# A change to a kernel

A Trainium2 kernel in raw Bass. Each change is traced through the code before it is run; then its result is given, and at the end why.

## The inputs

From the reference program:

~~~python
D_MODEL = 1024
BATCH = 1
SEQ = 512
DEPTH = 2
N_HEADS_A = 8
HEAD_DIM_A = 64
WIDTH_A = N_HEADS_A * HEAD_DIM_A
DILATED_PATTERNS = ((128, 1), (512, 4), (2048, 16))
N_POOL_GROUPS = 4
POOL_WINDOWS = (2, 4, 8, 16)
WIDTH_B = D_MODEL // 2
POOL_GROUP_DIM = WIDTH_B // N_POOL_GROUPS
MIX_WIDTH_EVEN = WIDTH_A + WIDTH_B
IN_WIDTH_EVEN = 3 * WIDTH_A + WIDTH_B
REL_BUCKETS = 32
REL_MAX_DISTANCE = 2048
N_HEADS_C = 4
INNER_C = 2 * D_MODEL
HEAD_DIM_C = INNER_C // N_HEADS_C
CONV_WIDTH = 4
QKV_BLOCK = 4
MLSTM_CHUNK = 64
D_FF = 256 * ((8 * D_MODEL // 3 + 255) // 256)
FFN_RESIDUAL = 0.5
RMS_EPS = 1e-6
N_EVEN = (DEPTH + 1) // 2
N_ODD = DEPTH // 2
kernel_name = 'hybrid_dilated_pool_mlstm_macaron'
~~~

The reference program's inputs, by name, type and shape:

~~~text
x: float32 [1, 512, 1024]
rel_bias: float32 [32, 8]
norm_gains: float32 [2, 3, 1024]
ffn_w_gate: float32 [2, 2, 1024, 2816]
ffn_w_up: float32 [2, 2, 1024, 2816]
ffn_w_down: float32 [2, 2, 2816, 1024]
ev_w_in: float32 [1, 1024, 2048]
ev_q_gain: float32 [1, 64]
ev_k_gain: float32 [1, 64]
ev_pool_w: float32 [1, 4, 128, 128]
ev_pool_scale: float32 [1, 512]
ev_w_out: float32 [1, 1024, 1024]
od_w_in: float32 [1, 1024, 4096]
od_conv_w: float32 [1, 4, 2048]
od_conv_b: float32 [1, 2048]
od_wq: float32 [1, 512, 4, 4]
od_wk: float32 [1, 512, 4, 4]
od_wv: float32 [1, 512, 4, 4]
od_w_gates: float32 [1, 6144, 8]
od_b_gates: float32 [1, 8]
od_skip: float32 [1, 2048]
od_out_gain: float32 [1, 2048]
od_w_out: float32 [1, 2048, 1024]
~~~

## The kernel

This version passes the check below. Parts that the changes do not touch are left out, as marked.

~~~python
import math
from contextlib import ExitStack
import numpy as np
import concourse.bass as bass
from concourse import mybir
F32 = mybir.dt.float32
F32R = mybir.dt.float32r
ACT = mybir.ActivationFunctionType
ALU = mybir.AluOpType
P = 128
T = 512
DM = 1024
KX = DM // P
NFFN = 4
FF = 2816
FT = FF // P
SLOTS = 4
KMAX = 8
EPS = 1e-6
HA, EA = 8, 64
# ... lines 21 to 29 left out
CT = INNER // P
HT_ = CT // HC
# ... lines 32 to 38 left out
PLAIN = (5, 4, 3, 3)
# ... lines 40 to 44 left out
TH_ = T // 2
GATE_UNIT = 8
WARM = 12
SPREAD = (4, 0, 5, 1, 6, 2, 7, 3)
C_NORM, C_CONV, C_CONVB, C_SKIP, C_GAIN, C_PSC, C_QG, C_KG, C_BG = 0, 48, 112, 128, 144, 160, 164, 165, 166
NPAR = 167
K_ID, K_ONE, K_HS, K_MASK, K_FIX, K_SEL, K_ROW = 0, 128, 256, 384, 416, 480, 516
# ... lines 52 to 108 left out
def trunk(nc, xT, par_d, cst_d, hot_d, relb_d, w3_d, wgr_d, poolw_d, pick_d, gu_d, down_d, down2_d, ein_d, eout_d,
          oin_d, oout_d, skew_d, out_d):
    ctx = ExitStack()
    with ctx:
        def sb(name, shape, dt=F32):
            return ctx.enter_context(nc.sbuf_tensor(name, shape, dt))
        def sem(name):
            return ctx.enter_context(nc.semaphore(name))
# ... lines 117 to 120 left out
        CST = sb("CST", [P, NCST])
        W3 = sb("W3", [P, 5, CT, 4])
        WP = sb("WP", [P, 2 * CT, 2 * HC])
# ... lines 124 to 129 left out
        def region(name, nbytes):
            base = nc.sbuf_base
            sb(name, [P, nbytes // 4])
            return base
        TB = T * 4
# ... lines 135 to 141 stand in the diff
        SB = KMAX * P * 4
        RING = at("RING", [P, 2 * SLOTS * KMAX * P], ring0, 0)
        RAW = [RING[:, 2 * s * KMAX * P:(2 * s + 1) * KMAX * P] for s in range(SLOTS)]
# ... lines 145 to 152 stand in the diff
        HOT = at("HOT", [P, BW], hr0, 6 * TB)
        HOTR = at("HOTR", [P, BW], hr0, 6 * TB, F32R)
        RELB = at("RELB", [P, HA], hr0, 15 * TB // 2)
        QK = at("QK", [P, 8, T], e0, 0)
        SQB = at("SQB", [P, 8, T], e0, 8 * TB)
        V = SQB
        G = at("G", [P, HA, T], e0, 16 * TB)
        U = at("U", [P, NG, PAD + T], e0, 24 * TB)
        WSUM = at("WSUM", [P, 2, PAD + T], e0, 24 * TB + NG * (PAD + T) * 4)
        POOLW = at("POOLW", [P, NG, P], e0, 31 * TB)
        ROWH = at("ROWH", [P, T], tmp0, 5 * TB, F32R)
        ROWL = at("ROWL", [P, T], tmp0, 6 * TB, F32R)
        PICK = at("PICK", [P, 8 * P], e0, 32 * TB)
        PICKR = at("PICKR", [P, 8 * P], e0, 32 * TB, F32R)
        WGR = at("WGR", [P, 3, CT, 4, 2 * HC], e0, 29 * TB)
        XM = at("XM", [P, CT, T], e0, 0)
        XC = at("XC", [P, CT, T], e0, CT * TB)
        MEM = at("MEM", [P, 2, T], e0, 2 * CT * TB, F32R)
        BD0 = at("BD0", [P, 3, HT_, P], tmp0, 5 * TB)
        YH = at("YH", [P, CT, T], e0, 0, F32R)
        YL = at("YL", [P, CT, T], e0, CT * TB, F32R)
        SZ = at("SZ", [P, CT, T], hr0, 0)
        Q = at("Q", [P, HT_, T], xr0, 0)
        AM = at("AM", [P, HT_, P], xr0, 4 * TB)
        AM0 = at("AM0", [P, HT_, P], tmp0, 2 * TB)
        PO = [0] + [sum(T - P * i for i in range(j)) for j in range(1, TT + 1)]
        PTL = at("PTL", [P, PO[TT]], xr0, 5 * TB, F32R)
        PTH = at("PTH", [P, PO[TT]], xr0, 8 * TB, F32R)
        VH = at("VH", [P, CT, T], e0, 0, F32R)
        VL = at("VL", [P, HT_, T], ring0, 6 * SB, F32R)
        BD = at("BD", [P, 3, HT_, P], xr0, 12 * TB)
        SQX = at("SQX", [P, T], xr0, 15 * TB)
# ... lines 185 to 197 stand in the diff
        PAIR = [RING[:, 4 * b * KMAX * P:4 * (b + 1) * KMAX * P] for b in range(2)]
        SQH = at("SQH", [P, T], tmp0, 2 * TB, F32R)
        SQL = at("SQL", [P, T], tmp0, 3 * TB, F32R)
# ... lines 201 to 206 left out
        PS = [BANKS[:, b, :] for b in range(8)]
        AUX = PS[4]
        x_in = [sem(f"x_in{m}") for m in range(KX)]
        half_in = [sem(f"half_in{j}") for j in range(2)]
        warm_ready, start_hi, start_lo = sem("warm_ready"), sem("start_hi"), sem("start_lo")
        par_in, cst_in, hot_in, skew_out, skew_in, prep_in, out_done = (
            sem(n) for n in ("par_in", "cst_in", "hot_in", "skew_out", "skew_in", "prep_in", "out_done"))
        weights_in = [sem(f"weights_in{s}") for s in range(SLOTS)]
        hi_ready, lo_ready, unit_done = sem("hi_ready"), sem("lo_ready"), sem("unit_done")
        bank_free = sem("bank_free")
        silu_ready, sr_ready, hh_ready, hl_ready = (sem(n) for n in ("silu_ready", "sr_ready", "hh_ready", "hl_ready"))
        xh_ready, xl_ready, sqt_ready, sq_ready = (sem(n) for n in ("xh_ready", "xl_ready", "sqt_ready", "sq_ready"))
        sq_hi, sq_lo = sem("sq_hi"), sem("sq_lo")
        norm_sum, std_ready, rstd_ready = sem("norm_sum"), sem("std_ready"), sem("rstd_ready")
        small_ready = sem("small_ready")
        bias_ready, bias_sum, bias_staged = sem("bias_ready"), sem("bias_sum"), sem("bias_staged")
        row_hi, row_lo, pick_ready, half_done, half_free = (
            sem(n) for n in ("row_hi", "row_lo", "pick_ready", "half_done", "half_free"))
        mem_clear = sem("mem_clear")
        qk_sq, qk_rows, row_std, row_rstd, qk_bcast, qk_normed = (
            sem(n) for n in ("qk_sq", "qk_rows", "row_std", "row_rstd", "qk_bcast", "qk_normed"))
        v_turned, v_ready = sem("v_turned"), sem("v_ready")
        s_done, s_shift, p_exp, p_inv, p_ready, pt_done, pt_ready, pv_done = (
            sem(n) for n in ("s_done", "s_shift", "p_exp", "p_inv", "p_ready", "pt_done", "pt_ready", "pv_done"))
        attn_hi, attn_lo, diff_ready, pool_mm, pool_hi, pool_lo = (
            sem(n) for n in ("attn_hi", "attn_lo", "diff_ready", "pool_mm", "pool_hi", "pool_lo"))
        tap0, conv_step, xc_ready, sz_ready, prep_ready = (
            sem(n) for n in ("tap0", "conv_step", "xc_ready", "sz_ready", "prep_ready"))
        gate_sum, gate_rows, fg_rows, fg_abs, log_rows = (
            sem(n) for n in ("gate_sum", "gate_rows", "fg_rows", "fg_abs", "log_rows"))
        a_rows, m_rows, mem_hi, mem_lo, sel_ready, a_turned, acol_ready = (
            sem(n) for n in ("a_rows", "m_rows", "mem_hi", "mem_lo", "sel_ready", "a_turned", "acol_ready"))
        bd_ready, item_done = sem("bd_ready"), sem("item_done")
        item_read = [sem(f"item_read{b}") for b in range(3)]
        wt_exp, wt_ready = sem("wt_exp"), sem("wt_ready")
        vh_ready, pth_ready, ptl_ready = sem("vh_ready"), sem("pth_ready"), sem("ptl_ready")
        num_done, den_abs, num_sq, ssq_step, tstd_ready, num_read = (
            sem(n) for n in ("num_done", "den_abs", "num_sq", "ssq_step", "tstd_ready", "num_read"))
        column_sum, factor_ready, den_ready = sem("column_sum"), sem("factor_ready"), sem("den_ready")
# ... lines 246 to 252 stand in the diff
        pair_in, pair_sum = ([sem(f"{n}{b}") for b in range(2)] for n in ("pair_in", "pair_sum"))
        late_in = [sem(f"late_in{s}") for s in range(SLOTS)]
        early_in, early_hi, early_lo, early_done, early_half, early_free = (
            sem(n) for n in ("early_in", "early_hi", "early_lo", "early_done", "early_half", "early_free"))
        vector_step, scalar_step, pool_step = sem("vector_step"), sem("scalar_step"), sem("pool_step")
# ... lines 258 to 271 left out
        SPREAD_BANK = (4, 5, 6, 7, 5, 4, 6, 7)
# ... lines 273 to 280 left out
        def block_banks(p):
            return 2 * (p % 2), 2 * (p % 2) + 1
        def plain_bank(f, n):
            return n + 1 if f < 2 and 4 <= n < 7 else n % 4
        def block_count(f, p):
            return sum(FT - PLAIN[i] for i in range(f)) + p - PLAIN[f]
# ... lines 287 to 293 left out
        def has_early(f, p):
            return p != ALONE[f] and 0 <= early_index(f, p) < EARLY
        def leads(f, p):
            return has_early(f, p) and (p == PLAIN[f] or not has_early(f, p - 1))
        def early_pairs(f):
            return [p for p in range(FT) if has_early(f, p)]
        def early_tiles(f, p):
            c, first = early_index(f, p) // 4, FT - LATE[f] - 12
# ... lines 302 to 312 left out
        NU = 2 * FT
        block = ctx.enter_context(nc.Block())
        @block.sync
        def _(sp):
            def load(q, j, src):
                sp.wait_ge(unit_done, 4 * q + j - 3)
                sp.dma_start(RAW[j][:, 0:src.shape[1]], src).then_inc(weights_in[j], 16)
            def load_half(q, j, src, first):
                sp.wait_ge(unit_done, 4 * q + j - 3)
                sp.dma_start(RAW[j][:].rearrange("p (m c) -> p m c", m=2),
                             src[:, :, first:first + 4 * P].rearrange("m p c -> p m c")).then_inc(weights_in[j], 16)
            def load_pair(f, p):
                b = p % 2
                sp.dma_start(ASR[:, b, 0, :], gu_d[f, 2 * p + 1, :, 0:4 * P]).then_inc(pair_in[b], 16)
                sp.dma_start(ASR[:, b, 1, :], gu_d[f, 2 * p, :, 4 * P:8 * P]).then_inc(pair_in[b], 16)
# ... lines 328 to 334 stand in the diff
                def load_early(p):
                    e = early_count(f, p)
                    if p == PLAIN[f]:
                        sp.wait_ge(unit_done, base + 4)
                    if e:
                        sp.wait_ge(early_done, e)
                    m, tiles = 2 * (early_index(f, p) % 4), early_tiles(f, p)
                    for third in early_pieces(f, p):
                        ks = [k for k in tiles if k // 8 == third]
                        first, n, at_ = ks[0] % 8 * P, len(ks) * P, (ks[0] - tiles[0]) * P
                        sp.dma_start(DRAW[:].rearrange("p (m c) -> p m c", m=2)[:, :, at_:at_ + n],
                                     down_d[f, 8 * third + m:8 * third + m + 2, :, first:first + n]
                                     .rearrange("m p c -> p m c")).then_inc(early_in, 16)
                plain = 2 * PLAIN[f]
# ... lines 349 to 355 stand in the diff
                    if n == plain + 1:
                        load_early(PLAIN[f])
                    elif n % 2 and p == ALONE[f]:
                        load_early(p + 1)
                    elif n % 2 and has_early(f, p) and not leads(f, p):
                        load_early(p)
                for m in range(KX):
                    n, tile = NU + m, PAIRED[m]
                    extra = LATE[f] - 6
                    sp.wait_ge(unit_done, base + n - 3)
                    if extra:
                        sp.dma_start(RAW[n % 4][:, 0:P], down_d[f, 8 + tile, :, 7 * P:8 * P]).then_inc(late_in[n % 4], 16)
                    sp.dma_start(RAW[n % 4][:, extra * P:LATE[f] * P], down2_d[f, tile]).then_inc(weights_in[n % 4], 16)
                if f == 0:
                    sp.wait_ge(early_done, EARLY)
                    for side in range(2):
                        rows = slice(P // 2 * side, P // 2 * side + P // 2)
                        sp.dma_start(RELB[rows, :], relb_d[0:P // 2]).then_inc(hot_in, 16)
                        sp.dma_start(HOT[rows, :], hot_d[0:P // 2]).then_inc(hot_in, 16)
                    sp.dma_start(PICK[:], pick_d).then_inc(prep_in, 16)
                    sp.dma_start(POOLW[:], poolw_d).then_inc(prep_in, 16)
                if f == 2:
                    sp.dma_start(WGR[:].rearrange("p a c o n -> p (a c o n)"), wgr_d).then_inc(prep_in, 16)
# ... lines 379 to 382 left out
            def projection(q0, n, src, after):
                with sp.Fori(1, n) as i:
# ... lines 385 to 446 left out
        def _(pe):
            def unit(q, j, kt, hi, lo, order=None, ready=None, bank=None):
                bank = j if bank is None else bank
# ... lines 450 to 452 left out
            def products(j, bank, order, n0, n1, hi, lo, ready=None):
                for n in range(n0, n1):
# ... lines 455 to 460 left out
                    last = pe.matmul(PS[bank][:], LO[j][:, c], hi(k), start=False, stop=(n == len(order) - 1))
# ... lines 462 to 498 left out
            def norm(r):
                one = SELR[:, HC:HC + 1].to_broadcast([P, P])
# ... lines 501 to 505 left out
            def bias_part(n):
# ... lines 507 to 509 left out
                if n >= 4:
                    pe.wait_ge(bias_staged, n - 3)
                h, (z0, z1) = n // 2, ((0, T), (T, BW))[n % 2]
                pe.matmul(PS[4 + n % 4][:, 0:z1 - z0], RB[:, h:h + 1].to_broadcast([P, P]),
# ... lines 514 to 538 stand in the diff
                    pe.wait_ge(bank_free, n + 2)
# ... lines 540 to 557 stand in the diff
                    e, tiles = early_count(f, p), early_tiles(f, p)
                    pe.wait_ge(early_lo, e + 1)
                    pe.wait_ge(hl_ready, 22 * f + tiles[-1] + 1)
                    if p == PLAIN[f]:
                        pe.wait_ge(bank_free, base + 2 * p + 3)
                    for half in range(2):
                        if e:
                            pe.wait_ge(early_free, 2 * e - 1 + half)
                        for k, h in enumerate(tiles):
                            col = slice((4 * half + k) * P, (4 * half + k) * P + P)
                            bank = PS[6 + half][:]
                            pe.matmul(bank, DHI[:, col], HH[:, h % 8, :], start=(k == 0), stop=False)
                            pe.matmul(bank, DHI[:, col], HL[:, h % 8, :], start=False, stop=False)
                            last = pe.matmul(bank, DLO[:, col], HH[:, h % 8, :], start=False, stop=(h == tiles[-1]))
                        last.then_inc(early_done if half else early_half, 1)
                kt = LATE[f]
                def hh(k):
                    return HH[:, (FT - kt + k) % 8, :]
                def hl(k):
                    return HL[:, (FT - kt + k) % 8, :]
# ... lines 578 to 609 left out
            def even_mixer():
# ... lines 611 to 619 left out
                def square_rows():
                    pe.wait_ge(bias_staged, 2 * HA)
                    for n, m in enumerate((0, 1, 4, 5, 2, 3, 6, 7)):
                        pe.wait_ge(qk_sq, m + 1 if n < 4 else max(m, 5) + 1)
                        group = 32 * (SPREAD.index(m) % 4)
                        last = pe.matmul(PS[5][group:group + 32, :], CST[:, K_HS + 16 * m:K_HS + 16 * m + 32],
                                         SQB[:, m, :], start=(n < 4), stop=(n >= 4))
                    last.then_inc(qk_rows, 1)
                def spread(n, part):
                    m, bank = SPREAD[n], SPREAD_BANK[n]
# ... lines 630 to 671 left out
                def turn_values(m):
# ... lines 673 to 677 left out
                    for j in range(TT):
                        last = pe.transpose(PS[4][:, j * P:j * P + P], SQB[:, 4 + m, j * P:j * P + P], ident)
# ... lines 680 to 688 left out
                def half_product(n, m, bank, k0, k1, first):
                    slot, col = n % SLOTS, m % 2 * 4 * P
                    for k in range(k0, k1):
# ... lines 692 to 694 left out
                        last = pe.matmul(PS[bank][:], LO[slot][:, c], HH[:, first + k, :], start=False, stop=(k == 3))
# ... lines 696 to 726 left out
                def turn(st):
                    _, i = STEPS[st]
                    for half in range(2):
# ... lines 730 to 733 left out
                        for j in range(i + 1):
                            last = pe.transpose(PS[2 + half][:, j * P:j * P + P],
                                                TMP[:, 2 * (st % 2) + half, j * P:j * P + P], ident)
                        last.then_inc(pt_done, 1)
                def values(st):
# ... lines 739 to 748 left out
                    for j in range(i + 1):
                        for half in range(2):
                            head = 2 * hp + half
                            last = pe.matmul(PS[6 + hp % 2][EA * half:EA * half + EA, i * P:i * P + P],
# ... lines 753 to 780 left out
            def odd_mixer():
# ... lines 782 to 784 left out
                def bank(item):
# ... lines 786 to 789 left out
                def joined(h):
                    pe.wait_ge(bd_ready, h + 1)
                    ps = bank((h, "A", 0))
                    for c in range(HT_):
                        last = pe.matmul(ps[:, c * P:c * P + P], (BD if h else BD0)[:, 0, c, :],
                                         (BD if h else BD0)[:, 1, c, :], start=True, stop=True)
                    last.then_inc(item_done, 1)
                for u in range(4, 2 * CT):
                    unit(q0 + u // 4, u % 4, KX, xh, xl)
                    m, z = u - GATE_UNIT, u - CT
                    if 0 <= m < CT and m % 2:
# ... lines 801 to 803 left out
                        for g, (tokens, tile) in enumerate(((XC, m - 1), (XC, m), (XM, m - 1), (XM, m))):
                            last = pe.matmul(AUX[32 * g:32 * g + 2 * HC, :], WP[:, g // 2 * CT + tile, :],
# ... lines 806 to 811 left out
                    if z == 12:
                        pe.wait_ge(a_rows, 1)
                        for j in range(TT):
                            last = pe.transpose(PS[6][:, HC * j:HC * j + HC], TMP[0:HC, 4, j * P:j * P + P],
# ... lines 816 to 829 left out
                def value(h, c):
                    ps = bank((h, "v", c))
                    for j in range(TT):
                        last = pe.matmul(ps[:, j * P:j * P + P], XM[:, HT_ * h + c, j * P:j * P + P],
# ... lines 834 to 842 left out
                def score(h, j):
# ... lines 844 to 846 left out
                    for c in range(HT_):
                        last = pe.matmul(ps[:, 0:T - P * j], XC[:, HT_ * h + c, j * P:j * P + P], Q[:, c, j * P:],
                                         start=(c == 0), stop=(c == HT_ - 1))
                    last.then_inc(item_done, 1)
                for h in range(HC):
# ... lines 852 to 868 left out
                    for j in range(TT):
# ... lines 870 to 872 left out
                        for c in range(HT_):
# ... lines 874 to 878 left out
                            last = pe.matmul(PS[c][:, j * P:], VL[:, c, keys], pth, start=False, stop=end)
# ... lines 880 to 884 left out
                        last = pe.matmul(PS[4][:, j * P:], one, ptl, start=False, stop=end)
# ... lines 886 to 910 left out
        def _(act):
# ... lines 912 to 957 left out
            def block_ffn(f, q0, r, after):
                base = 4 * q0
                def split(n, cols):
                    j = n % SLOTS
                    act.wait_ge(weights_in[j], 16 * ((base + n) // 4 + 1))
                    if LATE[f] == 7 and NU <= n < NU + KX:
                        act.wait_ge(late_in[j], 16 * (2 * (f - 1) + (n - NU) // SLOTS + 1))
                    act.activation(HI[j][:, cols], RAW[j][:, cols], ACT.Copy).then_inc(hi_ready, 1)
                def sums_split(p, i):
                    g = block_count(f, p)
# ... lines 968 to 971 left out
                    act.activation(ASH[:, p % 2, 2 * i:2 * i + 2, :], ASR[:, p % 2, 2 * i:2 * i + 2, :],
                                   ACT.Copy).then_inc(sum_hi, 1)
# ... lines 974 to 976 left out
                def h_high(p):
                    act.wait_ge(bank_free, base + 2 * p + 6)
                    if has_early(f, p) and p - 8 in early_tiles(f, p):
                        act.wait_ge(early_done, early_count(f, p) + 1)
                    act.activation(HH[:, p % 8, :], SG[:, p % 2, :], ACT.Copy).then_inc(hh_ready, 1)
                def early_split(p):
# ... lines 983 to 994 stand in the diff
                    split(4, whole)
                    squares_high(now)
                    form_inputs(f, 0)
# ... lines 998 to 1062 left out
                split(2 * first + 1, right)
                silu(first - 1, 1.0)
                for p in range(first, FT):
                    nxt = p + 1 if p + 1 < FT else None
# ... lines 1067 to 1083 stand in the diff
                        early_split(p)
                    silu(p, -1.0)
                    if has_early(f, p):
                        h_high(p)
                split(NU + 2, late)
                h_high(FT - 1)
# ... lines 1090 to 1099 left out
            def even_mixer():
                act.wait_ge(hot_in, 64)
                act.activation(HOTR[:], HOT[:], ACT.Copy).then_inc(bias_ready, 1)
                act.activation(RB[:], RELB[:], ACT.Copy).then_inc(bias_ready, 1)
                def staged(n):
                    h, (z0, z1) = n // 2, ((0, T), (T, BW))[n % 2]
                    act.wait_ge(bias_sum, n + 1)
                    act.activation(STG[h // 4][:, h % 4, z0:z1], PS[4 + n % 4][:, 0:z1 - z0],
                                   ACT.Copy).then_inc(bias_staged, 1)
# ... lines 1109 to 1341 left out
        def _(dve):
# ... lines 1343 to 1380 left out
            def form(f, a):
                gain, done = C_NORM + 8 * GAIN_OF[f], 4 * f + a
                dve.wait_ge(form_in, done + 1)
                dve.scalar_tensor_tensor(BFR[:, a, 0, :], X[:, a, 0:TH_], par(gain + a), MID[:, 0, :], ALU.mult,
                                         ALU.subtract).then_inc(form_step, 1)
                dve.tensor_tensor(BFR[:, a, 1, :], MID[:, 3, :], MID[:, 0, :], ALU.subtract)
                dve.wait_ge(form_step, 2 * done + 1)
                dve.scalar_tensor_tensor(BFR[:, a, 2, :], BFR[:, a, 0, :], -1.0, MID[:, 3, :], ALU.mult,
                                         ALU.subtract).then_inc(form_step, 1)
                dve.wait_ge(form_step, 2 * done + 2)
                dve.scalar_tensor_tensor(BFR[:, a, 3, :], BFR[:, a, 2, :], -1.0, MID[:, 2, :], ALU.mult,
                                         ALU.subtract).then_inc(form_made, 1)
# ... lines 1393 to 1403 left out
            def block_ffn(f, q0, r, after):
                base = 4 * q0
                def split(n, cols):
                    j = n % SLOTS
                    dve.wait_ge(hi_ready, base + n + 1)
                    dve.tensor_tensor(LO[j][:, cols], RAW[j][:, cols], HI[j][:, cols].bitcast(F32),
                                      ALU.subtract).then_inc(lo_ready, 1)
                def sums_second(p):
# ... lines 1412 to 1414 left out
                    dve.tensor_tensor(ASR[:, b, 2, :], ASR[:, b, 1, :], RAW[2 * b][:, 0:4 * P],
                                      ALU.add).then_inc(sum_made, 1)
                def sums_third(p):
                    b, g = p % 2, block_count(f, p)
                    dve.wait_ge(sum_made, 2 * g + 1)
                    dve.tensor_tensor(ASR[:, b, 3, :], ASR[:, b, 2, :], RAW[2 * b][:, 4 * P:8 * P],
                                      ALU.add).then_inc(sum_made, 1)
                def sums_split(p, i):
                    g = block_count(f, p)
                    dve.wait_ge(sum_hi, 2 * g + 1 + i)
                    dve.tensor_tensor(ASL[:, p % 2, 2 * i:2 * i + 2, :], ASR[:, p % 2, 2 * i:2 * i + 2, :],
                                      ASH[:, p % 2, 2 * i:2 * i + 2, :].bitcast(F32), ALU.subtract).then_inc(sum_lo, 1)
                def gate(p):
                    if p < PLAIN[f]:
                        src = PS[plain_bank(f, 2 * p)]
# ... lines 1430 to 1436 stand in the diff
                    if p < PLAIN[f]:
                        src = PS[plain_bank(f, 2 * p + 1)]
# ... lines 1439 to 1476 stand in the diff
                    dve.tensor_tensor(two_halves(DLO, n), two_halves(DRAW, n), two_halves(DHI, n).bitcast(F32),
                                      ALU.subtract).then_inc(early_lo, 1)
                def early_add(p, half):
                    e, m = early_count(f, p), 2 * (early_index(f, p) % 4) + half
                    dve.wait_ge(early_done if half else early_half, e + 1)
                    dve.scalar_tensor_tensor(X[:, m, :], PS[6 + half][:], 0.5, X[:, m, :], ALU.mult,
                                             ALU.add).then_inc(early_free, 1)
                whole, right = slice(0, KMAX * P), slice(4 * P, KMAX * P)
                now, first, late = GAIN_OF[f], PLAIN[f], slice(0, LATE[f] * P)
                if f == 0:
                    split(4, whole)
                    squares_low(now)
                    form(f, 0)
# ... lines 1490 to 1492 left out
                    form(f, 1)
                    form_split(f, 0)
                    split(6, whole)
                    up(0)
                    form(f, 2)
# ... lines 1498 to 1500 left out
                    up(1)
                    form(f, 3)
# ... lines 1503 to 1512 left out
                elif f == 1:
# ... lines 1514 to 1534 left out
                    up(1)
# ... lines 1536 to 1538 left out
                    up(2)
                else:
                    squares_low(now)
                    form_split(f, 2)
                    form(f, 3)
# ... lines 1544 to 1547 left out
                    up(0)
# ... lines 1549 to 1552 left out
                    up(1)
                dve.wait_ge(sum_made, 2 * block_count(f, first) + 2)
# ... lines 1555 to 1557 left out
                gate(first - 1)
                split(2 * first + 1, right)
                up(first - 1)
                for p in range(first, FT):
# ... lines 1562 to 1585 stand in the diff
                        sums_split(nxt, 1)
                        up(p)
                        early_add(p, 0)
                        split(2 * nxt + 1, right)
                        early_add(p, 1)
                    elif nxt:
                        sums_second(nxt)
# ... lines 1593 to 1602 stand in the diff
                        gate(p)
                        split(2 * nxt + 1, right)
# ... lines 1605 to 1614 stand in the diff
                        split(NU + 2, late)
                        up(p)
                split(NU + 3, late)
                def split_behind(m):
# ... lines 1619 to 1637 left out
            def even_mixer():
# ... lines 1639 to 1644 left out
                def project(n):
                    dve.wait_ge(unit_done, N_EIN + n + 1)
# ... lines 1647 to 1737 left out
            def odd_mixer():
# ... lines 1739 to 1758 left out
                for lq in range(8):
                    for j in range(SLOTS):
# ... lines 1761 to 1770 left out
                        if c == CT + 12:
                            for n in range(2):
                                dve.wait_ge(mem_hi, n + 1)
                                last = dve.tensor_tensor(MEM[32:32 + HC, n, :], TMP[0:HC, 2 + n, :],
# ... lines 1775 to 1921 left out
        def _(pool):
# ... lines 1923 to 1970 left out
            def gate_weights():
                pool.wait_ge(prep_in, 64)
                flat = [CT, 4, 2 * HC]
                for t in range(3):
                    last = pool.tensor_tensor(WGR[:, t], WGR[:, t], W3[:, t].unsqueeze(3).to_broadcast([P] + flat),
# ... lines 1976 to 1983 left out
            def block_diagonals(h):
# ... lines 1985 to 1987 left out
                for t in range(3):
                    w = W3[:, (3, 4, 2)[t], HT_ * h:HT_ * h + HT_, :].unsqueeze(2).to_broadcast([P, HT_, 32, 4])
                    out = (BD if h else BD0)[:, t].rearrange("p c (g o) -> p c g o", g=32)
                    last = pool.tensor_tensor(out, w, mask, ALU.mult)
# ... lines 1992 to 2047 left out
def lay_out(a):
    w = {}
    w["xT"] = a["x"][0].T.reshape(KX, P, T).transpose(1, 0, 2)
    gate, up, down = (a[n].reshape((NFFN,) + a[n].shape[2:]) for n in ("ffn_w_gate", "ffn_w_up", "ffn_w_down"))
# ... lines 2052 to 2091 left out
~~~

## The check

Each version is built for the chip and then run in the instruction-level simulator with its race detector on. The run must end, and the outputs must be finite and agree with the reference within bounds. A version can fail by a data race, a semaphore race, a deadlock, NaN or inf, wrong values, a read of memory that it has not written, or a refusal by the build. The simulator fills memory that was never written with NaN and refuses most reads of bytes that still belong to an earlier tile.

## Change 1, to the kernel above

~~~diff
--- before.py
+++ after.py
@@ -135,7 +135,7 @@
         ring0 = region("ring", 2 * SLOTS * KMAX * P * 4)
         xr0 = region("x_region", 16 * TB)
         hr0 = region("h_region", 16 * TB)
-        e0 = region("mixer_region", 34 * TB)
+        e0 = region("mixer_region", 35 * TB)
         tmp0 = region("tmp_region", 8 * TB)
         def at(name, shape, base, offset, dt=F32):
             return nc.alloc_sbuf_tensor_at(name, shape, dt, offset=base + offset)
@@ -145,8 +145,8 @@
         LO = [at(f"LO{s}", [P, KMAX * P], ring0, 2 * s * SB, F32R) for s in range(SLOTS)]
         HI = [at(f"HI{s}", [P, KMAX * P], ring0, (2 * s + 1) * SB, F32R) for s in range(SLOTS)]
         TMP = at("TMP", [P, 8, T], tmp0, 0)
-        XH = at("XH", [P, KX, T], xr0, 0, F32R)
-        XL = at("XL", [P, KX, T], xr0, 8 * TB, F32R)
+        XHL = at("XHL", [P, 2, KX, T], xr0, 0, F32R)
+        XH, XL = XHL[:, 0], XHL[:, 1]
         HH = at("HH", [P, 8, T], hr0, 0, F32R)
         HL = at("HL", [P, 8, T], hr0, 8 * TB, F32R)
         STG = [at(f"STG{n}", [P, HA // 2, BW], hr0, 8 * n * TB) for n in range(2)]
@@ -185,13 +185,14 @@
         SQY = at("SQY", [P, T], xr0, 21 * TB // 2)
         WT2 = at("WT2", [P, 2 * P], xr0, 15 * TB // 2)
         WT = [TMP[:, 0, :], TMP[:, 1, 0:3 * P], WT2[:], TMP[:, 1, 3 * P:T]]
-        BF = at("BF", [P, 4, 4, TH_], e0, 0, F32R)
+        FORMS = at("FORMS", [P, 2, 2, 16 * TH_], e0, 0, F32R)
+        BFHL = FORMS[:, :, 0, :].rearrange("p m (k i t) -> p m k i t", k=4, i=4)
+        BF, BFL = BFHL[:, 0], BFHL[:, 1]
+        ASL, ASH = (FORMS[:, m, 1, :].rearrange("p (b i c) -> p b i c", b=2, i=4) for m in range(2))
         BFR = at("BFR", [P, 4, 4, TH_], e0, 16 * TB)
-        BFL = at("BFL", [P, 4, 4, TH_], e0, 16 * TB, F32R)
         ASR = at("ASR", [P, 2, 4, T], e0, 8 * TB)
-        ASL = at("ASL", [P, 2, 4, T], e0, 8 * TB, F32R)
-        ASH = at("ASH", [P, 2, 4, T], e0, 24 * TB, F32R)
-        MID = at("MID", [P, 4, TH_], e0, 32 * TB)
+        MID = at("MID", [P, 6, TH_], e0, 32 * TB)
+        MIDS = MID[:, 0:4, :].rearrange("p (m n) t -> p m n t", m=2)
         DRAW = at("DRAW", [P, KMAX * P], tmp0, 4 * TB)
         DLO = at("DLO", [P, KMAX * P], tmp0, 4 * TB, F32R)
         DHI = at("DHI", [P, KMAX * P], tmp0, 6 * TB, F32R)
@@ -246,7 +247,9 @@
         y_pre, y_ready, yh_ready, yl_ready = (sem(n) for n in ("y_pre", "y_ready", "yh_ready", "yl_ready"))
         one_done, five_done, six_done, seven_done = (
             sem(n) for n in ("one_done", "five_done", "six_done", "seven_done"))
-        one_copied, mid_made, three_done = (sem(n) for n in ("one_copied", "mid_made", "three_done"))
+        one_copied, five_copied, six_copied, seven_copied, three_done = (
+            sem(n) for n in ("one_copied", "five_copied", "six_copied", "seven_copied", "three_done"))
+        up_added, low_joined, gate_added = sem("up_added"), sem("low_joined"), sem("gate_added")
         form_in, form_step, form_made, form_hi, form_lo = (
             sem(n) for n in ("form_in", "form_step", "form_made", "form_hi", "form_lo"))
         sum_made, sum_hi, sum_lo = sem("sum_made"), sem("sum_hi"), sem("sum_lo")
@@ -328,7 +331,7 @@
             def first_pairs(f):
                 for p in (PLAIN[f], PLAIN[f] + 1):
                     if f == 2:
-                        sp.wait_ge(five_done, block_count(1, FT - 2 + p % 2) + 1)
+                        sp.wait_ge(seven_done, block_count(1, FT - 2 + p % 2) + 1)
                     load_pair(f, p)
             def block_ffn(f, q0, after):
                 base = 4 * q0
@@ -349,7 +352,7 @@
                 for n in range(SLOTS, NU):
                     u = n if n < plain else n ^ 1
                     if n % 2 == 0 and n // 2 >= PLAIN[f] + 2:
-                        sp.wait_ge(five_done, block_count(f, n // 2 - 2) + 1)
+                        sp.wait_ge(seven_done, block_count(f, n // 2 - 2) + 1)
                         load_pair(f, n // 2)
                     load(q0 + n // 4, n % 4, gu_d[f, u])
                     p = n // 2 - 1
@@ -514,25 +517,37 @@
                           HOTR[:, z0:z1], start=True, stop=True).then_inc(bias_sum, 1)
             def block_ffn(f, q0, r):
                 base = 4 * q0
-                def product(out, w_hi, w_lo, tokens):
-                    x_hi, x_lo = tokens
+                def product(out, w_hi, w_lo, tokens, fresh=True, shares=False):
                     for k in range(4):
                         c = slice(k * P, k * P + P)
-                        pe.matmul(out, w_hi[:, c], x_hi(k), start=(k == 0), stop=False)
-                        pe.matmul(out, w_hi[:, c], x_lo(k), start=False, stop=False)
-                        last = pe.matmul(out, w_lo[:, c], x_hi(k), start=False, stop=(k == 3))
+                        both = tokens(k)
+                        pe.matmul(out, w_hi[:, c], both[:, 0, :], start=(fresh and k == 0), stop=False,
+                                  skip_group_check=shares)
+                        pe.matmul(out, w_hi[:, c], both[:, 1, :], start=False, stop=False, skip_group_check=shares)
+                        last = pe.matmul(out, w_lo[:, c], both[:, 0, :], start=False, stop=(k == 3),
+                                         skip_group_check=shares)
+                    return last
+                def chained(bank, w_hi, w_lo, tokens, fresh):
+                    parts = bank.rearrange("p (m t) -> p m t", m=2)
+                    for k in range(4):
+                        c = slice(k * P, k * P + P)
+                        both = tokens(k)
+                        pe.matmul(parts, w_hi[:, c], both, start=(fresh and k == 0), stop=False, skip_group_check=True)
+                        last = pe.matmul(parts[:, 0, :], w_lo[:, c], both[:, 0, :], start=False, stop=(k == 3),
+                                         skip_group_check=True)
                     return last
                 def plain(tile, half):
                     t = slice(TH_ * half, TH_ * half + TH_)
-                    return (lambda k: XH[:, tile + k, t]), (lambda k: XL[:, tile + k, t])
+                    return lambda k: XHL[:, :, tile + k, t]
                 def form(i):
-                    return (lambda k: BF[:, k, i, :]), (lambda k: BFL[:, k, i, :])
+                    return lambda k: BFHL[:, :, k, i, :]
                 def summed(p, i):
                     return ASH[:, p % 2, i, :], ASL[:, p % 2, i, :]
                 def block(p):
                     n, g = base + 2 * p, block_count(f, p)
                     up, gate = 2 * (p % 2), 2 * (p % 2) + 1
                     up_bank, gate_bank = (PS[i] for i in block_banks(p))
+                    chain = PS[4 + p % 2]
                     left, right = slice(0, 4 * P), slice(4 * P, 8 * P)
                     low, high = slice(0, TH_), slice(TH_, T)
                     pe.wait_ge(lo_ready, n + 1)
@@ -540,18 +555,20 @@
                     if p == PLAIN[f]:
                         pe.wait_ge(std_ready, r + 1)
                         pe.wait_ge(form_lo, 4 * f + 4)
-                    if g:
-                        pe.wait_ge(mid_made, 5 * g - 2)
-                    product(PS[5][:, low], HI[up][:, left], LO[up][:, left], plain(0, 0)).then_inc(one_done, 1)
+                    if g >= 2:
+                        pe.wait_ge(low_joined, g if p == PLAIN[f] else g - 1)
+                    chained(chain, HI[up][:, left], LO[up][:, left], plain(0, 0), True).then_inc(one_done, 1)
                     pe.wait_ge(sum_lo, 2 * g + 1)
-                    product(PS[4][:, low], *summed(p, 0), form(1)).then_inc(seven_done, 1)
-                    product(gate_bank[:, high], *summed(p, 1), form(0)).then_inc(five_done, 1)
+                    product(up_bank[:, high], *summed(p, 1), form(0), True, True).then_inc(five_done, 1)
                     pe.wait_ge(one_copied, g + 1)
                     pe.wait_ge(sum_lo, 2 * g + 2)
-                    product(PS[5][:, low], *summed(p, 2), form(2)).then_inc(six_done, 1)
-                    product(up_bank[:, low], HI[up][:, right], LO[up][:, right], plain(4, 0)).then_inc(unit_done, 1)
-                    product(up_bank[:, high], *summed(p, 3), plain(4, 1)).then_inc(three_done, 1)
-                    pe.wait_ge(mid_made, 5 * g + 2)
+                    chained(chain, *summed(p, 2), form(2), False).then_inc(six_done, 1)
+                    pe.wait_ge(five_copied, g + 1)
+                    product(up_bank[:, low], HI[up][:, right], LO[up][:, right], plain(4, 0),
+                            False, True).then_inc(unit_done, 1)
+                    pe.wait_ge(six_copied, g + 1)
+                    chained(chain, *summed(p, 0), form(1), False).then_inc(seven_done, 1)
+                    product(up_bank[:, high], *summed(p, 3), plain(4, 1), False, True).then_inc(three_done, 1)
                     pe.wait_ge(lo_ready, n + 2)
                     product(gate_bank[:, low], HI[gate][:, right], LO[gate][:, right], form(3)).then_inc(unit_done, 1)
                 def early(p):
@@ -983,12 +1000,27 @@
                     n = len(early_tiles(f, p))
                     act.wait_ge(early_in, 16 * early_loads(f, p))
                     act.activation(two_halves(DHI, n), two_halves(DRAW, n), ACT.Copy).then_inc(early_hi, 1)
+                def halves(ap):
+                    return ap.rearrange("p (h t) -> p h t", h=2)
                 def copy_one(p):
                     g = block_count(f, p)
                     act.wait_ge(one_done, g + 1)
                     if g:
-                        act.wait_ge(mid_made, 5 * g - 1)
-                    act.activation(MID[:, 0, :], PS[5][:, 0:TH_], ACT.Copy).then_inc(one_copied, 1)
+                        act.wait_ge(up_added, 2 * g)
+                    act.activation(MIDS[:, :, 0, :], halves(PS[4 + p % 2]), ACT.Copy).then_inc(one_copied, 1)
+                def copy_five(p):
+                    up_bank, gate_bank = block_banks(p)
+                    act.wait_ge(five_done, block_count(f, p) + 1)
+                    act.activation(PS[gate_bank][:, TH_:T], PS[up_bank][:, TH_:T], ACT.Copy).then_inc(five_copied, 1)
+                def copy_six(p):
+                    act.wait_ge(six_done, block_count(f, p) + 1)
+                    act.activation(MIDS[:, :, 1, :], halves(PS[4 + p % 2]), ACT.Copy).then_inc(six_copied, 1)
+                def copy_seven(p):
+                    g = block_count(f, p)
+                    act.wait_ge(seven_done, g + 1)
+                    if g:
+                        act.wait_ge(low_joined, g)
+                    act.activation(MID[:, 4, :], PS[4 + p % 2][:, TH_:T], ACT.Copy).then_inc(seven_copied, 1)
                 whole, right = slice(0, KMAX * P), slice(4 * P, KMAX * P)
                 now, first, late = GAIN_OF[f], PLAIN[f], slice(0, LATE[f] * P)
                 if f == 0:
@@ -1067,17 +1099,29 @@
                     copy_one(p)
                     if p == first:
                         h_high(p - 1)
+                        copy_five(p)
                         early_split(p)
                     elif not has_early(f, p - 1):
+                        copy_five(p)
                         h_high(p - 1)
                     if nxt:
                         split(2 * nxt, whole)
-                        split(2 * nxt + 1, right)
+                        if p > first and has_early(f, p - 1):
+                            copy_five(p)
+                            split(2 * nxt + 1, right)
+                            copy_six(p)
+                        else:
+                            copy_six(p)
+                            split(2 * nxt + 1, right)
                         sums_split(nxt, 0)
                         sums_split(nxt, 1)
                     else:
                         split(NU, late)
+                        if has_early(f, p - 1):
+                            copy_five(p)
+                        copy_six(p)
                         split(NU + 1, late)
+                    copy_seven(p)
                     if p == ALONE[f]:
                         early_split(p + 1)
                     elif has_early(f, p) and not leads(f, p):
@@ -1430,7 +1474,7 @@
                         dve.wait_ge(unit_done, base + 2 * p + 1)
                     else:
                         src = PS[block_banks(p)[1]]
-                        dve.wait_ge(mid_made, 5 * block_count(f, p) + 5)
+                        dve.wait_ge(gate_added, block_count(f, p) + 1)
                     dve.tensor_tensor(GT[:, p % 2, :], src[:], RSTD[:], ALU.mult).then_inc(bank_free, 1)
                 def up(p):
                     dve.wait_ge(sr_ready, 22 * f + p + 1)
@@ -1439,38 +1483,30 @@
                         dve.wait_ge(unit_done, base + 2 * p + 2)
                     else:
                         src = PS[block_banks(p)[0]]
+                        dve.wait_ge(up_added, 2 * block_count(f, p) + 2)
                     dve.tensor_tensor(SG[:, p % 2, :], src[:], GT[:, p % 2, :], ALU.mult).then_inc(bank_free, 1)
-                def mid_two(p):
-                    g = block_count(f, p)
-                    dve.wait_ge(one_copied, g + 1)
-                    dve.wait_ge(six_done, g + 1)
-                    dve.tensor_tensor(MID[:, 2, :], PS[5][:, 0:TH_], MID[:, 0, :], ALU.add).then_inc(mid_made, 1)
-                def mid_five(p):
-                    g = block_count(f, p)
-                    dve.wait_ge(mid_made, 5 * g + 1)
-                    dve.wait_ge(five_done, g + 1)
-                    dve.tensor_tensor(MID[:, 1, :], PS[block_banks(p)[1]][:, TH_:T], MID[:, 2, :],
-                                      ALU.add).then_inc(mid_made, 1)
-                def mid_three(p):
-                    g = block_count(f, p)
-                    dve.wait_ge(mid_made, 5 * g + 1)
-                    dve.wait_ge(seven_done, g + 1)
-                    dve.tensor_tensor(MID[:, 3, :], PS[4][:, 0:TH_], MID[:, 2, :], ALU.add).then_inc(mid_made, 1)
                 def halves(ap):
                     return ap.rearrange("p (h t) -> p h t", h=2)
                 def whole_up(p):
                     g = block_count(f, p)
                     bank = halves(PS[block_banks(p)[0]])
-                    dve.wait_ge(mid_made, 5 * g + 2)
+                    dve.wait_ge(six_copied, g + 1)
                     dve.wait_ge(three_done, g + 1)
-                    dve.tensor_tensor(bank, bank, MID[:, 0:2, :], ALU.add).then_inc(mid_made, 1)
+                    for part in range(2):
+                        if part:
+                            dve.wait_ge(up_added, 2 * g + 1)
+                        dve.tensor_tensor(bank, bank, MIDS[:, part, :, :], ALU.add).then_inc(up_added, 1)
+                def join_low(p):
+                    g = block_count(f, p)
+                    dve.wait_ge(seven_copied, g + 1)
+                    dve.tensor_tensor(MID[:, 5, :], PS[4 + p % 2][:, 0:TH_], MID[:, 4, :],
+                                      ALU.add).then_inc(low_joined, 1)
                 def whole_gate(p):
-                    g = block_count(f, p)
                     bank = halves(PS[block_banks(p)[1]])
-                    dve.wait_ge(mid_made, 5 * g + 3)
+                    dve.wait_ge(low_joined, block_count(f, p) + 1)
                     dve.wait_ge(unit_done, base + 2 * p + 2)
-                    dve.tensor_tensor(bank, bank, MID[:, 3, :].unsqueeze(1).to_broadcast([P, 2, TH_]),
-                                      ALU.add).then_inc(mid_made, 1)
+                    dve.tensor_tensor(bank, bank, MID[:, 5, :].unsqueeze(1).to_broadcast([P, 2, TH_]),
+                                      ALU.add).then_inc(gate_added, 1)
                 def early_split(p):
                     dve.wait_ge(early_hi, early_count(f, p) + 1)
                     n = len(early_tiles(f, p))
@@ -1562,24 +1598,15 @@
                     nxt = p + 1 if p + 1 < FT else None
                     if has_early(f, p):
                         if leads(f, p):
-                            if p > first:
-                                early_split(p)
-                            mid_two(p)
-                            mid_five(p)
-                            mid_three(p)
-                            if p == first:
-                                early_split(p)
+                            early_split(p)
                         sums_second(nxt)
                         sums_third(nxt)
                         dve.wait_ge(sum_made, 2 * block_count(f, nxt) + 2)
                         split(2 * nxt, whole)
                         if not leads(f, p):
-                            mid_two(p)
-                            mid_five(p)
-                            mid_three(p)
-                        if not leads(f, p):
                             early_split(p)
                         sums_split(nxt, 0)
+                        join_low(p)
                         whole_up(p)
                         whole_gate(p)
                         gate(p)
@@ -1593,10 +1620,8 @@
                         sums_third(nxt)
                         dve.wait_ge(sum_made, 2 * block_count(f, nxt) + 2)
                         split(2 * nxt, whole)
-                        mid_two(p)
-                        mid_five(p)
-                        mid_three(p)
                         sums_split(nxt, 0)
+                        join_low(p)
                         whole_up(p)
                         sums_split(nxt, 1)
                         whole_gate(p)
@@ -1605,10 +1630,8 @@
                         up(p)
                     else:
                         split(NU, late)
-                        mid_two(p)
-                        mid_five(p)
-                        mid_three(p)
                         split(NU + 1, late)
+                        join_low(p)
                         whole_up(p)
                         whole_gate(p)
                         gate(p)
~~~

### Trace

1. The diff, in order.
 - Mixer region grows from 34 to 35 TB (TB = 2048 bytes).
 - XH and XL become slices of XHL.
 - BF, BFL, ASL and ASH become slices of FORMS. MID grows to 6 rows, and MIDS is a view of rows 0-3.
 - Semaphore `mid_made` goes. `five_copied`, `six_copied`, `seven_copied`, `up_added`, `low_joined` and `gate_added` come.
 - SP waits on `seven_done` instead of `five_done`.
 - PE `product`, `chained` and `block` are rewritten: chain bank PS[4 + p%2], five into the up bank, new order.
 - ACT gets `copy_five`, `copy_six` and `copy_seven` and a new place for each.
 - DVE drops `mid_two`, `mid_five` and `mid_three`. It gets `join_low` and a two-part `whole_up`, and `early_split` moves.

2. Layout. 16*TH_*4 = 16384 bytes = 8 TB, so FORMS[m, n] starts at (2m+n)*8 TB. BF is at 0, ASL at 8, BFL at 16 and ASH at 24 TB, the same places as before. XHL is 16 TB at xr0, with XL at 8 TB, also as before. MID at 32 TB has 6 rows of 1024 bytes and ends at 35 TB, exactly the new region end. PICK and MEM end at 34 TB, so rows 4 and 5 are new bytes. The SBUF total grows by 2048 bytes per partition. Several resident tensors are in left-out lines, so the total cannot be formed.

3. Operands. `both` is [P, 2, 256], with a step of 4096 elements in XHL and 8192 in FORMS. Both fit the 16-bit step. 512 output columns fill one 2 KiB bank, the limit the Trainium skill's PSUM page gives for one matmul. `copy_five` is ScalarE, PSUM to PSUM in fp32, which is allowed. Each DVE add has one PSUM input and one SBUF input.

4. Arithmetic of the chain. The low half of the bank takes W_hi*x_hi + W_lo*x_hi; the high half takes W_hi*x_lo. The halves of "one" go to MID[0] and MID[2]. After six, the halves of one+six go to MID[1] and MID[3]. `MIDS[:, 0]` is rows 0,1 and `MIDS[:, 1]` is rows 2,3. So `whole_up` adds one (both parts) to up-low and one+six (both parts) to up-high. Old up-high was three + five + six + one; the new bank holds five + three before the adds. The same sum results. After seven, MID[5] = low + high = one+six+seven, which is the old MID[3].

5. Could the written bits spoil the up bank? Five on `up_bank[:, high]` has start at k=0: it clears the bank's bits and sets those of the high columns. Up-low then runs with `fresh=False`. Its bits are clear, so the first matmul overwrites and later ones add. Three on the high half adds onto five. No start falls between these. The PSUM page names this idiom for disjoint columns. It closes.

6. Gate bank. ACT writes five into gate-high, then PE starts gate-low with start=True. The start clears bits, not data, and nothing accumulates onto gate-high afterwards. DVE reads it as plain data. PE passes `five_copied` before up-low, hence before gate-low, so ACT and PE do not meet in this bank.

7. Reuse of the chain bank. f=0, p=5, g=0: PS[5]; the earlier plain gate reads are covered by `bank_free, n + 2`. p=6, g=1: PS[4], whose norm reader is covered by `std_ready` at p=5. p=7, g=2: `low_joined` >= 1 means p=5's join has read PS[5]. A later p waits g-1, the join of p-2. At p == PLAIN of f=1 it waits g, so every join is done. Within a block, six waits `one_copied` and seven waits `six_copied`. `copy_seven` and `join_low` are ordered by `seven_copied`.

8. Is MID rewritten too soon? `copy_one(p)` waits `up_added` 2g, both adds of the previous block, and `copy_six` follows it on ACT. MID[4] waits `low_joined` g. MID[5] is read by `whole_gate(p-1)`; DVE's `gate(p-1)` waits `gate_added` before the next `join_low`. `form` reads MID before `form_lo`, which PE waits for before one_done of the first block.

9. `copy_five` and older readers of the two banks: PE waits for `up(p-2)` through `bank_free` before one, so five_done carries that order. `whole_up` waits `six_copied` and `three_done`; matmuls complete in order, so up-low is complete too. The second add waits `up_added` 2g+1.

10. `load_pair` overwrites ASR rows 0 and 1, which alias ASL rows 0 and 1. Their readers are seven and five; seven is now the later, and SP waits on `seven_done`. Rows 2 and 3 are rewritten by DVE in iteration p+1, after `whole_up(p)` waited `three_done`. ASH rows 0 and 1 follow the pair load, if the left-out waits of `sums_split` include it.

11. Deadlock, non-lead early p: DVE's `early_split(p)` now stands before `join_low(p)`. It needs ACT's `early_split(p)`, which follows `copy_seven(p)`. That needs seven_done(p) and `low_joined` g, the joins before p only. ACT's `sums_split(nxt, ...)` before it needs sums that DVE made before `early_split`. PE's seven needs `sum_lo` of p, from the previous iteration, and ACT's copies. No cycle. At p == first, ACT runs `copy_five` then `early_split`, and DVE begins with `early_split`; PE's five needs only pre-loop sums.

12. Is `copy_five` called once for every p? First: its own branch. No early at p-1: the `elif`. Early at p-1: after `split(2 * nxt, whole)`, or after `split(NU, late)` for p=21. That split needs only up(p-1) done, and `split(2 * nxt + 1, right)` before `copy_six` only gate(p-1). Each case gives one call.

13. A removed wait: PE's old `mid_made, 5 * g + 2` held gate-low until PS[5] had been read. Now `join_low(21)` may read PS[5] while PE enters the down units. The banks of those units are in left-out lines 578-609. The default bank is j, 0 to 3, and PS[6] and PS[7] serve the early products. The printed lines show no down write to PS[5], so no race follows from them.

14. The forecast is a pass. The riskiest new access is the five/three sum sharing the up bank with up-low, closed by `False, True` on up-low after `five_copied`. What remains open is the unseen down-unit banks, the left-out waits of `sums_split` and the space total.

Verdict before the run: it passes the check (chance of passing: 70 in 100).

### Result

The version passed the check. It also gave the right result on a Trainium2 chip.

## Why change 1 passed

A near version failed with a data race:

~~~text
RaceCondition: Single-core race (core 0)
WRITE(BFR_96) without proper synchronization with prior op READ(YH_82) which is PE instruction #8390, but this WRITE is only synchronized with PE instructions through #8363.
Prior Instruction I-10828 :  PE Matmult out=[dt.float32@BANKS_set:[[4096, 128], [1, 512]]] in=[dt.float32r@YH_82_set+4096:[[8192, 128], [1, 512]], dt.float32r@LO0_50_set:[[1024, 128], [1, 128]]] start_tensor_calc=False stop_tensor_calc=False tile_size=(128, 128) tile_position=(0, 0) 
[cut]
~~~

From that version to this one:

~~~diff
--- before.py
+++ after.py
@@ -186,10 +186,10 @@
         WT2 = at("WT2", [P, 2 * P], xr0, 15 * TB // 2)
         WT = [TMP[:, 0, :], TMP[:, 1, 0:3 * P], WT2[:], TMP[:, 1, 3 * P:T]]
-        BFR = at("BFR", [P, 4, 4, TH_], e0, 8 * TB)
-        BFHL = at("BFHL", [P, 2, 4, 4, TH_], e0, 0, F32R)
+        FORMS = at("FORMS", [P, 2, 2, 16 * TH_], e0, 0, F32R)
+        BFHL = FORMS[:, :, 0, :].rearrange("p m (k i t) -> p m k i t", k=4, i=4)
         BF, BFL = BFHL[:, 0], BFHL[:, 1]
-        ASR = at("ASR", [P, 2, 4, T], e0, 16 * TB)
-        ASL = at("ASL", [P, 2, 4, T], e0, 16 * TB, F32R)
-        ASH = at("ASH", [P, 2, 4, T], e0, 24 * TB, F32R)
+        ASL, ASH = (FORMS[:, m, 1, :].rearrange("p (b i c) -> p b i c", b=2, i=4) for m in range(2))
+        BFR = at("BFR", [P, 4, 4, TH_], e0, 16 * TB)
+        ASR = at("ASR", [P, 2, 4, T], e0, 8 * TB)
         MID = at("MID", [P, 6, TH_], e0, 32 * TB)
         MIDS = MID[:, 0:4, :].rearrange("p (m n) t -> p m n t", m=2)
~~~

The riskiest place is the overlay of the mixer region. YH, of CT tiles of one TB each, starts at `e0`, and YL starts at `CT * TB`. The message's matmul reads YH from element 4096, byte 16384, which is 8 TB. The near version had `BFR = at("BFR", [P, 4, 4, TH_], e0, 8 * TB)`, so BFR, 16384 bytes, covered 8 to 16 TB: PE #8390 reads 512 elements, 8 to 9 TB, the first of those bytes. The writer was ordered with PE only through #8363, 27 instructions earlier.

This version keeps `BFR = at("BFR", [P, 4, 4, TH_], e0, 16 * TB)`, as the kernel before the change had it. The strided FORMS lets BF and BFL share one operand while lying 16 TB apart, so BFL can stay in place on BFR. With BFHL contiguous, BFL fell at 8 TB and BFR went with it.

BFR now lies over 16 to 24 TB, in YL. Whether the reads there end by #8363 cannot be read from the page, since the projection and its waits are left out; the clean run shows no race. The rule, from the message: a write over bytes that PE reads must be synchronized past that read.

Within the block, `product(up_bank[:, high], *summed(p, 1), form(0), True, True)` alone starts the up bank, and up-low and three pass `False, True`.

The trace in hindsight. The forecast was right. One word of step 12 is too strong: `split(2 * nxt, whole)` does not need "only up(p-1)". From the second block of a layer on, SP issues that load after its wait on `seven_done` of p-1, and PE runs seven after up-low; it is still work of block p-1, so step 12's conclusion stands. Step 2 decided most: it recounted FORMS in 8 TB pieces and found BF, ASL, BFL and ASH "the same places as before", which is the fact the near version lacked. It did not set BFR against YH, the pair of that message. Steps 4 and 5 close the new sums and the shared up bank. Step 7's norm reader of PS[4], step 10's `sums_split` waits and step 13's down-unit banks rested on left-out lines; the clean run settles these under the simulator, and the right result on the chip agrees. The build settles the space total that step 2 could not form.

To carry over. When buffers laid over another phase's tensors are moved so that two of them form one strided operand, compare each new byte range, the raw source included, with the earlier phase's last PE reads and with the waits of its first writer.
